# A change to a kernel

A Trainium2 kernel in raw Bass. Each change is traced through the code before it is run; then its result is given, and at the end why.

## The inputs

From the reference program:

~~~python
D_MODEL = 1024
BATCH = 1
SEQ = 1024
DEPTH = 2
CHUNK = 64
N_MIXERS = 2
EPS = 1e-6
SGU_BLOCK = 128
GMLP_HIDDEN = 2 * D_MODEL
SGU_GROUPS = 8
SGU_GROUP_DIM = GMLP_HIDDEN // SGU_GROUPS
N_HEADS = 16
HEAD_DIM = D_MODEL // N_HEADS
LEFT_CHUNKS = 8
BAND = (LEFT_CHUNKS + 1) * CHUNK
REL_MIN = -(CHUNK - 1)
REL_MAX = 128
N_REL = REL_MAX - REL_MIN + 1
D_FF = -(-(8 * D_MODEL) // (3 * 256)) * 256
N_A = (DEPTH + 1) // 2
N_B = DEPTH // 2
kernel_name = "hybrid_gmlp_chunkattn_trunk"
_drawn_inputs = setup_inputs
def setup_inputs(seed: int = 0) -> dict:
    key = jax.random.key(seed)
    ks = jax.random.split(key, 16)
    f32 = jnp.float32
    def nrm(k, shape, scale):
        return jax.random.normal(k, shape, f32) * scale
    return {
        "x": jax.random.normal(ks[0], (BATCH, SEQ, D_MODEL), f32),
        "norm_mix_g": 1.0 + nrm(ks[1], (DEPTH, D_MODEL), 0.05),
        "norm_ffn_g": 1.0 + nrm(ks[2], (DEPTH, D_MODEL), 0.05),
        "final_g": 1.0 + nrm(ks[3], (D_MODEL,), 0.05),
        "a_w_in": nrm(ks[4], (N_A, D_MODEL, 2 * GMLP_HIDDEN), D_MODEL ** -0.5),
        "a_v_gain": 1.0 + nrm(ks[5], (N_A, GMLP_HIDDEN), 0.05),
        "a_w_s": nrm(ks[6], (N_A, SGU_GROUPS, SGU_BLOCK, SGU_BLOCK), 0.5 * SGU_BLOCK ** -0.5),
        "a_b_s": 1.0 + nrm(ks[7], (N_A, SGU_GROUPS, SGU_BLOCK), 0.1),
        "a_w_out": nrm(ks[8], (N_A, GMLP_HIDDEN, D_MODEL), GMLP_HIDDEN ** -0.5),
        "b_w_qkv": nrm(ks[9], (N_B, D_MODEL, 3 * N_HEADS * HEAD_DIM), D_MODEL ** -0.5),
        "b_rel_bias": nrm(ks[10], (N_B, N_HEADS, N_REL), 0.5),
        "b_w_out": nrm(ks[11], (N_B, N_HEADS * HEAD_DIM, D_MODEL), (N_HEADS * HEAD_DIM) ** -0.5),
        "ffn_w_gate": nrm(ks[12], (DEPTH, D_MODEL, D_FF), D_MODEL ** -0.5),
        "ffn_w_up": nrm(ks[13], (DEPTH, D_MODEL, D_FF), D_MODEL ** -0.5),
        "ffn_w_down": nrm(ks[14], (DEPTH, D_FF, D_MODEL), D_FF ** -0.5),
    }
def setup_inputs(seed=0):
    import zlib
    import numpy as np
    out = dict(_drawn_inputs(seed))
    spreads = {}
    factors = {'a_v_gain': 4.039}
    for name, (base, spread) in spreads.items():
        noise = np.random.default_rng([zlib.crc32(name.encode()), seed]).standard_normal(out[name].shape)
        drawn = base * np.exp(spread * noise) if base else spread * noise
        out[name] = __import__('jax').numpy.asarray(drawn.astype(out[name].dtype))
    for name, factor in factors.items():
        out[name] = (out[name] * factor).astype(out[name].dtype)
    return out
~~~

## The kernel

This version passes the check below. Parts that the changes do not touch are left out, as marked.

~~~python
from contextlib import ExitStack
import concourse.bass as bass
from concourse import mybir
F32 = mybir.dt.float32
F32R = mybir.dt.float32r
ALU = mybir.AluOpType
ACT = mybir.ActivationFunctionType
P = 128
SEQ = 1024
D = 1024
KT = D // P
HALF = SEQ // 2
NH2 = SEQ // HALF
UNIT = 1024
CHUNK = 64
EPS = 1e-6
GMLP = 2 * D
GROUPS = 8
GDIM = GMLP // GROUPS
BLOCKS = SEQ // P
CB = GMLP // 512
HEADS = 16
HD = D // HEADS
PAIRS = HEADS // 2
LEFT = 8 * CHUNK // P
WIN = (LEFT + 1) * P
N_REL = 192
SHIFT = P
SPLIT = 512 - SHIFT
REV = WIN + P - 1
MASKED = -1e30
D_FF = 2816
CHUNKS = D_FF // (2 * P)
Y_DVE = 5
RAW = 2
RING = 6
U_V = CB * 4
U_G = GROUPS * 4
U_F = CHUNKS * 6
U_B = PAIRS * 4
B_V, B_G = 0, U_V
B_F1 = B_G + U_G
B_B = B_F1 + U_F
B_F2 = B_B + U_B
UNITS = B_F2 + U_F
def ge(eng, sem, value):
    if isinstance(value, int) and value <= 0:
        return
    eng.wait_ge(sem, value)
def repeat(eng, n, body):
    body(0, True, False)
    with eng.Fori(1, n - 1) as it:
        body(it, False, False)
    body(n - 1, False, True)
def trunk(nc, x_t, gains, v_gain, w_s_t, b_s, rel_rev, ident_d, w_units, out_t):
    v_scratch = nc.dram_tensor("v_scratch", [BLOCKS, P, GMLP], F32).ap()
    rel_scratch_t = nc.dram_tensor("rel_scratch", [HEADS, REV], F32)
    rel_scratch = rel_scratch_t.ap()
    with ExitStack() as ctx:
        def sb(name, shape, dt=F32, at=ctx):
            return at.enter_context(nc.sbuf_tensor(name, shape, dt))
        def sem(name):
            return ctx.enter_context(nc.semaphore(name))
        bank = [ctx.enter_context(nc.psum_tensor(f"bank{i}", [P, 512], F32)) for i in range(4)]
        scores = ctx.enter_context(nc.psum_tensor("scores", [P, 1024], F32))
        probs_t = ctx.enter_context(nc.psum_tensor("probs_t", [P, 1024], F32))
# ... lines 67 to 87 left out
        rowmax = sb("rowmax", [P, 3])
        negmax = sb("negmax", [P, 3])
        rowsum = sb("rowsum", [P, 3])
        rowinv = sb("rowinv", [P, 3])
        with ExitStack() as a:
            y_hi = sb("y_hi", [P, 2, SEQ], F32R, a)
# ... lines 94 to 110 left out
        v2 = sb("v2", [P, BLOCKS, 2, P], F32R)
        bias = sb("bias", [P, 2, WIN])
        prob = [sb(f"prob{i}", [P, WIN]) for i in range(3)]
        pt_hi += [sb("pt_hi1", [P, 2 * WIN // P, P], F32R)]
        pt_lo += [sb("pt_lo1", [P, 2 * WIN // P, P], F32R)]
# ... lines 116 to 140 left out
            def __init__(self, name):
                self.mm = sem(name + "_mm")
                self.act = sem(name + "_act")
                self.full = sem(name + "_full")
                self.hi = sem(name + "_hi")
                self.lo = sem(name + "_lo")
                self.down = sem(name + "_down")
                self.added = sem(name + "_added")
        hid = {"G": Hidden("g"), "F1": Hidden("f1"), "F2": Hidden("f2")}
        p_done, p_read = sem("p_done"), sem("p_read")
        p_hi = sem("p_hi")
        qk_done, biased, neg_done, exp_done = sem("qk_done"), sem("biased"), sem("neg_done"), sem("exp_done")
        inv_done, normed, t_done = sem("inv_done"), sem("normed"), sem("t_done")
        pt_hi_done, pt_lo_done, pv_done = sem("pt_hi_done"), sem("pt_lo_done"), sem("pv_done")
        o_hi_done, o_lo_done = sem("o_hi_done"), sem("o_lo_done")
        o_moved, o_added = sem("o_moved"), sem("o_added")
        bias_in, bias_masked, k2_zero = sem("bias_in"), sem("bias_masked"), sem("k2_zero")
# ... lines 158 to 160 left out
        def r32(ap):
            return ap.bitcast(F32)
        def toks(h):
            return slice(h * HALF, (h + 1) * HALF)
        NORMS = ["load", "G", "F1", "B", "F2"]
        def x_final(eng, n, h, k):
            before = NORMS[n]
            if before == "load":
                eng.wait_ge(x_in[h][k], 16)
            elif before == "B":
                eng.wait_ge(p_read, p_number(PAIRS - 1, f"out{h}", k) + 1)
            else:
                its = GROUPS if before == "G" else CHUNKS
                eng.wait_ge(hid[before].added, 16 * (its - 1) + 8 * h + k + 1)
        def sums(n, h):
            return atmp[0] if (n, h) == (3, 0) else acc
        def square_buffer(n, h, k):
            return atmp[1 if (n, h) == (3, 0) else k % 2]
        def mean_bank(n, h):
            return bank[4 + h] if NORMS[n] in ("load", "B") else bank[4 * h]
        def out_events(name, lo, hi):
            return [((name, n), n % 2) for n in range(lo, hi)]
# ... lines 183 to 195 left out
        before = {(pair, event): max([m for m in range(n) if plan[m][2] == b], default=-1)
                  for n, (pair, event, b) in enumerate(plan)}
        bank_of = {(pair, event): bank[b] for pair, event, b in plan}
        P_BODY = len(order[1])
        def by_pair(table, it, event):
            if isinstance(it, int):
                return table[it, event]
            assert all(table[pair, event] == table[1, event] + (pair - 1) * P_BODY for pair in range(1, PAIRS - 1))
            return it * P_BODY + (table[1, event] - P_BODY)
        def p_number(it, what, i=0):
            return by_pair(number, it, (what, i))
        def p_bank(it, what, i=0):
            return bank_of[it if isinstance(it, int) else 1, (what, i)]
# ... lines 209 to 211 left out
        NEXT_Q = [{8: (0,), 9: (1, 2), 11: (3, 4), 13: (5, 6), 14: (7,)}, {16: (0,), 17: (1, 2), 18: (3, 4), 19: (5,)}]
        LAG = 3
        STEPS = 16 + LAG + 1
        def step(s):
            return 2 * (s // 4) + s % 2, s % 4 // 2
        def window(s):
            return max(0, LEFT - step(s)[0]) * P
        def pt_tiles(pt, s):
            return pt[s // 2 % 2][:, s % 2 * (WIN // P) + window(s) // P:(s % 2 + 1) * (WIN // P), :]
        def flipped(ap):
            return ap.rearrange("p (t c) -> p t c", c=P)[:, :, ::-1]
        def tiled(ap):
            return ap.rearrange("p (t c) -> p t c", c=P)
        def rows_of(head):
            return slice(head * HD, (head + 1) * HD)
        def v2_part(h, lo):
            quarters = v2[:, 4 * h:4 * h + 4, :, :].rearrange("p t a (b c) -> p t (a b) c", c=HD)
            return quarters[:, :, 1:3, :] if lo else quarters[:, :, 0::3, :]
        def by_head(ap):
            return ap[:, :].rearrange("p (t a c) -> p t a c", t=4, a=2)
# ... lines 232 to 234 left out
            def unit(u, r, split):
                ge(sp, w_split, split)
                src = w_units[u] if isinstance(u, int) else w_units[bass.ds(u, 1), :, :].rearrange("u p n -> (u p) n")
                sp.dma_start(raw[r][:, :], src).then_inc(raw_in[r], 16)
            def load_x(h):
                for k in range(KT):
                    sp.dma_start(x[:, k, toks(h)], x_t[k][:, toks(h)]).then_inc(x_in[h][k], 16)
# ... lines 242 to 265 left out
        def _(pool):
            def split(u, r, loads, slot):
                pool.wait_ge(raw_in[r], loads)
                pool.sem_inc(taken)
                pool.tensor_scalar(w_hi[slot][:, :], raw[r][:, :], 1.0, 1.0, ALU.mult, ALU.mult).then_inc(w_split, 1)
                pool.wait_ge(w_split, u * 2 + 1)
                pool.tensor_tensor(w_lo[slot][:, :], raw[r][:, :], r32(w_hi[slot][:, :]),
                                   ALU.subtract).then_inc(w_split, 1)
            def units(base, count, per, used, peeled=1):
                def one(it):
                    for s in range(per):
                        used(it, s)
                        split(it * per + (base + s), (base + s) % RAW,
                              it * (16 * per // RAW) + 16 * ((base + s) // RAW + 1), s)
                for it in range(peeled):
                    one(it)
                with pool.Fori(peeled, count) as it:
                    one(it)
            def used_v(it, s):
                if s < 3:
                    ge(pool, v_used, it * 3 + (s - 2))
                else:
                    ge(pool, v_done, it * 8)
            def used_g(it, s):
                if isinstance(it, int):
                    pool.wait_ge(v_done, CB * BLOCKS)
                elif s < 2:
                    pool.wait_ge(hid["G"].mm, it * 4 + (s - 1))
                else:
                    pool.wait_ge(hid["G"].down, it * 16)
            def used_f(name):
                def used(it, s):
                    if not isinstance(it, int):
                        if s < 4:
                            pool.wait_ge(hid[name].mm, it * 4 + (s // 2 - 1))
# ... lines 301 to 310 left out
            def used_b(it, s):
                if isinstance(it, int) and it == 0:
                    pool.wait_ge(hid["F1"].mm, 4 * CHUNKS - 1 + s // 2)
                elif isinstance(it, int):
                    last = [number[0, ("q first", 1)], number[0, ("k", 1)], number[0, ("v", 1)], number[0, ("q", 1)]][s]
                    pool.wait_ge(p_done, last + 1)
                else:
                    last = p_number(1, *[("out1p", 7), ("k", 1), ("v", 1), ("q", 1)][s])
                    pool.wait_ge(p_done, it * P_BODY + (last + 1 - 2 * P_BODY))
# ... lines 320 to 336 left out
        def _(pe):
            def product(out, lhs, rhs, start, stop, signal=None):
                (lh, ll), (rh, rl) = lhs, rhs
                pe.matmul(out, lh, rh, start=start, stop=False)
                pe.matmul(out, lh, rl, start=False, stop=False)
                last = pe.matmul(out, ll, rh, start=False, stop=stop)
                if signal is not None:
                    last.then_inc(signal, 1)
            def w(slot, lo, hi):
                return w_hi[slot][:, lo:hi], w_lo[slot][:, lo:hi]
            def hn(k, sl):
                return hn_hi[:, k, sl], hn_lo[:, k, sl]
            def project(outs, slot, unit, h, norm, signal=None, hooks=(), each=False):
                pe.wait_ge(w_split, (unit + (len(outs) - 1)) * 2 + 2)
                for k in range(KT):
                    pe.wait_ge(hn_done, 16 * norm + 8 * h + k + 1)
                    for i, out in enumerate(outs):
                        product(out, w(slot + i, k * P, (k + 1) * P), hn(k, toks(h)), k == 0, k == KT - 1,
                                signal if k == KT - 1 and (each or i == len(outs) - 1) else None)
                    for at, hook in hooks:
                        if at == k:
                            hook()
            def mean(n, h):
                pe.wait_ge(acc_done, 7 * (NH2 * n + h) + 7)
                pe.matmul(mean_bank(n, h)[:, :], ones[:, :], sums(n, h)[:, :], start=True, stop=True).then_inc(mean_done, 1)
            def v_block(it, first, last):
                for th in range(NH2):
                    for j in range(4):
                        if first and th == 0 and j == 3:
                            mean(0, 1)
                        pe.wait_ge(w_split, it * 8 + (2 * j + 2))
                        for kk in range(2):
                            k = 2 * j + kk
                            pe.wait_ge(hn_done, 8 * th + k + 1)
                            for t in range(4 * th, 4 * th + 4):
                                if k == 0:
                                    ge(pe, v_gelu, it * 8 + (t - 7))
                                end = t == 4 * th + 3 and kk == 1 and th == 1 and j < 3
                                product(bank[t][:, :], hn(k, slice(t * P, (t + 1) * P)), w(j, kk * 512, kk * 512 + 512),
                                        k == 0, k == KT - 1, v_done if k == KT - 1 else v_used if end else None)
            def hidden(name, u0, per, it, last, norm, event, hi, lo, hooks):
                s = hid[name]
                def make(j):
                    h, f = divmod(j, 2)
                    ge(pe, s.full, it * 4 + (j - 1))
                    event(it, h, f, s, hooks.get(j, ()))
                def share(h, n, f):
                    d = 8 * h + n
                    slot = per - 2 + f
                    if f == 0:
                        ge(pe, s.added, it * 16 + (d - 3))
                    product(bank[4 + d % 4][:, :], w(slot, n * P, (n + 1) * P),
                            (hi[:, f, toks(h)], lo[:, f, toks(h)]), f == 0, f == 1, s.down if f == 1 else None)
                def down(h, ahead=0):
# ... lines 391 to 399 left out
                    for n in range(KT):
                        for f in range(2 if n >= ahead else 0):
                            share(h, n, f)
                        if n < ahead:
                            share(h, n, 1)
                if not last:
                    for j in range(4):
                        make(j)
# ... lines 408 to 413 left out
                    def mean_0():
                        pe.wait_ge(s.full, it * 4 + 3)
                        mean(norm + 1, 0)
# ... lines 417 to 419 left out
            def gmlp_event(it, h, f, s, hooks):
                def u(f):
                    pe.wait_ge(v_gelu, (CB - 1) * BLOCKS + 2 * f + 2)
                    project([bank[2 * f + 1][:, :]], f, it * 4 + (B_G + f), h, 0, None, hooks)
                start = isinstance(it, int) and it == 0 and h == 0
                if not start:
                    u(f)
                elif f == 0:
# ... lines 428 to 430 left out
                pe.wait_ge(ws_lo_done, it + 1)
                ch = slice(f * P, (f + 1) * P)
                for t in range(4):
                    product(bank[2 * f][:, t * P:(t + 1) * P], (v_hi[h][:, t, ch], v_lo[h][:, t, ch]),
                            (ws_hi[:, :], ws_lo[:, :]), True, True, s.mm if t == 3 else None)
            def ffn_event(u0, norm):
                def event(it, h, f, s, hooks):
                    project([bank[2 * f][:, :], bank[2 * f + 1][:, :]], 2 * f, it * 6 + (u0 + 2 * f), h, norm, s.mm, hooks)
                return event
            def fill(it, what, i=0):
                ge(pe, p_read, by_pair(before, it, (what, i)) + 1)
                return p_bank(it, what, i)
            def part(it, what, h, k, unit, slot):
                if k == 0:
                    fill(it, what, h)
                    pe.wait_ge(w_split, unit * 2 + 2)
                product(p_bank(it, what, h)[:, :], w(slot, k * P, (k + 1) * P), hn(k, toks(h)), k == 0, k == KT - 1,
                        p_done if k == KT - 1 else None)
            def out_product(it, name, n, slot):
                out = fill(it, name, n)
                if name == "out1p":
                    pe.wait_ge(o_lo_done, it * 2)
                product(out[:, :], w(slot, n * P, (n + 1) * P), (o_hi[:, :], o_lo[:, :]), True, True, p_done)
            def scores_of(it, s):
# ... lines 455 to 458 left out
                ge(pe, biased, it * 16 + s)
                off = window(s)
                tq = slice(i * P, (i + 1) * P)
                parts = ([(off, SPLIT)] if off < SPLIT else []) + [(max(off, SPLIT), WIN)]
                for at, to in parts:
                    tk = slice((i - LEFT) * P + at, (i - LEFT) * P + to)
                    out = scores[:, SHIFT + at:SHIFT + to]
                    pe.matmul(out, q2[:, head, tq], k2_hi[:, head, tk], start=True, stop=False)
                    mm = pe.matmul(out, q2[:, head, tq], k2_lo[:, head, tk], start=False, stop=True)
                mm.then_inc(qk_done, 1)
            def transpose_probs(it, s):
                i = step(s)[0]
                pe.wait_ge(normed, it * 16 + (s + 1))
                ge(pe, pt_lo_done, it * 16 + s)
                for j in range(max(0, LEFT - i), LEFT + 1):
                    t = pe.transpose(probs_t[:, j * P:(j + 1) * P], prob[s % 3][:, j * P:(j + 1) * P], ident[:, :])
                t.then_inc(t_done, 1)
            def values(it, c):
# ... lines 477 to 482 left out
                for key, q, n in both + ([(i - LEFT, 0, 1)] if i >= LEFT else []) + [(i + 1, 1, 1)]:
                    tiles = WIN // P
                    at = q * tiles + key - (i + q - LEFT)
                    cols = slice((2 * head + q) * P, (2 * head + q + n) * P)
                    out = bank[3][:, cols]
                    if n == 2:
                        out = tiled(out)
                    parts = [pt[c % 2][:, at:at + tiles:tiles - 1, :] if n == 2 else pt[c % 2][:, at, :]
                             for pt in (pt_hi, pt_lo)]
                    pe.matmul(out, v2[:, key, head, :], parts[0], start=head == 0 and key == both[0][0] and n == 2, stop=False)
                    mm = pe.matmul(out, v2[:, key, head, :], parts[1], start=False, stop=head == 1 and q == 1)
                    if q == 1:
                        mm.then_inc(pv_done, 1)
            def attention(it, first, last):
# ... lines 497 to 506 left out
                for m in range(STEPS):
# ... lines 508 to 513 left out
                    if m in (1, 3):
# ... lines 515 to 519 left out
                        tr.then_inc(p_done, 1)
                    for h in range(NH2 if not last else 0):
                        for k in NEXT_Q[h].get(m, ()):
                            part(it, "q", h, k, u + 3, 3)
                    if m >= 5 and m % 2 == 1:
                        values(it, (m - 5) // 2)
                    for n in OUT1P.get(m, ()) if not first else ():
                        out_product(it, "out1p", n, 0)
                    for n in OUT0.get(m, ()):
# ... lines 529 to 531 left out
                        out_product(it, "out0", n, 3 if last else 0)
                if not last:
                    for k in range(6, KT):
                        part(it, "q", 1, k, u + 3, 3)
# ... lines 536 to 545 left out
            def gmlp(it, first, last):
                hidden("G", B_G, 4, it, last, 0, gmlp_event, y_hi, y_lo, {})
            repeat(pe, GROUPS, gmlp)
            def ffn1(it, first, last):
                hooks = {1: ((1, lambda: mean(1, 1)),)} if first else {}
                hidden("F1", B_F1, 6, it, last, 1, ffn_event(B_F1, 1), h_hi, h_lo, hooks)
# ... lines 552 to 554 left out
            def ffn2(it, first, last):
                def hook():
                    mean(3, 1)
                def banks_free():
                    pe.wait_ge(p_read, p_number(PAIRS - 1, "out1", 7) + 1)
                hooks = {0: ((KT - 1, banks_free),), 1: ((2, hook),)} if first else {}
                hidden("F2", B_F2, 6, it, last, 3, ffn_event(B_F2, 3), h_hi, h_lo, hooks)
# ... lines 562 to 564 left out
        def _(act):
            def square(n, h, k):
                x_final(act, n, h, k)
                halves = NH2 * n + h
                if k == 0:
                    ge(act, mean_done, halves)
                    dst = sums(n, h)
                else:
                    ge(act, acc_done, 7 * halves + max(0, k - (1 if (n, h) == (3, 0) else 2)))
                    dst = square_buffer(n, h, k)
                act.activation(dst[:, :], x[:, k, toks(h)], ACT.Square).then_inc(sq_done, 1)
            def std(n, h):
                act.wait_ge(mean_done, NH2 * n + h + 1)
                act.activation(rstd[h][:, :], mean_bank(n, h)[:, :], ACT.Sqrt, bias=eps[:, 0:1]).then_inc(std_done, 1)
            def squares(n, h, lo=0):
                for k in range(lo, KT):
                    square(n, h, k)
            def hi_tiles(n, h, lo=0, hi=KT):
                for k in range(lo, hi if n < 4 else 0):
                    act.wait_ge(hn_full, 16 * n + 8 * h + k + 1)
                    act.activation(hn_hi[:, k, toks(h)], full[k % 2][:, :], ACT.Copy).then_inc(hn_hi_done, 1)
            def last_half(n, event_3):
                squares(n, 0)
                if n == 1:
                    event_3()
                std(n, 0)
                if n > 1:
                    event_3()
                hi_tiles(n, 0)
                squares(n, 1)
                std(n, 1)
            vst = [atmp[0], atmp[1], full[0], full[1]]
            def v_block(it, first, last):
                for t in range(BLOCKS):
                    r = t % 4
                    act.wait_ge(v_done, it * 8 + (t + 1))
                    ge(act, v_ssq, it * 8 + (t - 3))
                    if not (first and t < 4):
                        act.wait_ge(v_out[r], it * 32 + 16 * (t // 4))
                    act.activation(vst[r][:, :], bank[t][:, :], ACT.Gelu_apprx_tanh).then_inc(v_gelu, 1)
                    act.wait_ge(v_gelu, it * 8 + (t + 1))
                    dst = v_scratch[t][:, it * 512:(it + 1) * 512] if isinstance(it, int) \
                        else v_scratch[t][:, bass.ds(it * 512, 512)]
                    act.dma_start(dst, vst[r][:, :]).then_inc(v_out[r], 16)
            def load_v(g, h):
                cols = slice(g * GDIM, (g + 1) * GDIM) if isinstance(g, int) else bass.ds(g * GDIM, GDIM)
                act.dma_start(v_raw[h][:, :, :], v_scratch[4 * h:4 * h + 4, :, cols].rearrange("t p n -> p t n")
                              ).then_inc(v_in[h], 16)
            def load_ws(g):
                if isinstance(g, int):
                    w_src, b_src = w_s_t[g], b_s[g:g + 1, :]
                else:
                    w_src = w_s_t[bass.ds(g, 1), :, :].rearrange("g q p -> (g q) p")
                    b_src = b_s[bass.ds(g, 1), :]
                act.dma_start(ws_raw[:, :], w_src).then_inc(ws_in, 16)
                act.dma_start(bs[:, :], b_src.broadcast_to([P, P])).then_inc(ws_in, 16)
            def hi_of_event(s, it, j, dst):
                act.wait_ge(s.full, it * 4 + (j + 1))
                h, f = divmod(j, 2)
                act.activation(dst[:, f, toks(h)], full[f][:, :], ACT.Copy).then_inc(s.hi, 1)
            def v_his(it, h):
                act.wait_ge(v_in[h], (it + 1) * 16)
                ge(act, hid["G"].mm, it * 4 + (2 * h - 2))
                for t in range(4):
                    act.activation(v_hi[h][:, t, :], v_raw[h][:, t, :], ACT.Copy,
                                   scale=rv[:, 4 * h + t:4 * h + t + 1]).then_inc(vs_hi, 1)
            def gmlp(it, first, last):
                s = hid["G"]
                if not last:
                    for h in range(NH2):
                        act.wait_ge(vs_lo, it * 8 + (4 * h + 4))
                        load_v(it + 1, h)
                act.wait_ge(ws_masked, it + 1)
                ge(act, s.mm, it * 4)
                act.activation(ws_hi[:, :], ws_raw[:, :], ACT.Copy).then_inc(ws_hi_done, 1)
                def event(j):
                    f = j % 2
                    act.wait_ge(s.mm, it * 4 + (j + 1))
                    act.activation(atmp[f][:, :], bank[2 * f + 1][:, :], ACT.Gelu_apprx_tanh).then_inc(s.act, 1)
                    hi_of_event(s, it, j, y_hi)
                    if f == 1 and not last:
                        v_his(it + 1, j // 2)
                for j in range(3):
                    event(j)
                if last:
                    last_half(1, lambda: event(3))
                    return
                event(3)
                act.wait_ge(ws_lo_done, it + 1)
                load_ws(it + 1)
            def ffn(name, n):
                def one(it, first, last):
                    s = hid[name]
                    def event(j):
                        f = j % 2
                        act.wait_ge(s.mm, it * 4 + (j + 1))
                        act.activation(atmp[f][:, :], bank[2 * f][:, :], ACT.Silu).then_inc(s.act, 1)
                        hi_of_event(s, it, j, h_hi)
                    for j in range(4):
                        if last and j == 3:
                            last_half(n, lambda: event(3))
                        else:
                            event(j)
                        if first and j == 0:
                            hi_tiles(n - 1, 1)
                return one
            def load_bias(pair):
                act.dma_start(bias[:, :, :], bass.AP(rel_scratch_t, pair * (2 * REV), [[1, P], [REV, 2], [1, WIN]])
                              ).then_inc(bias_in, 16)
            def p_hi_part(it, what, i, dst, src=None, scale=1.0):
                act.wait_ge(p_done, p_number(it, what, i) + 1)
                act.activation(dst, src if src is not None else p_bank(it, what, i)[:, :], ACT.Copy,
                               scale=scale).then_inc(p_hi, 1)
            def attention(it, first, last):
                def query_hi(it, h, name="q"):
                    act.wait_ge(p_done, p_number(it, name, h) + 1)
                    for head in range(2):
                        op = act.activation(flipped(q2[rows_of(head), head, toks(h)]),
                                            tiled(p_bank(it, name, h)[rows_of(head), :]), ACT.Copy, scale=HD ** -0.5)
                    op.then_inc(p_hi, 1)
                def key_hi(h):
                    act.wait_ge(p_done, p_number(it, "k", h) + 1)
                    for to in range(2):
                        for head in range(2):
                            op = act.activation(k2_hi[rows_of(head if to == 0 else 1 - head), head, toks(h)],
                                                p_bank(it, "k", h)[rows_of(head), :], ACT.Copy)
                    op.then_inc(p_hi, 1)
                def o_move(tiles):
                    act.wait_ge(pv_done, it * 8 + (2 * tiles + 2))
                    ge(act, o_added, it * 8 + 2 * tiles)
                    for head in range(2):
                        act.activation(o_side[rows_of(head), :], bank[3][rows_of(1 - head), head * 2 * P:(head + 1) * 2 * P],
                                       ACT.Copy).then_inc(o_moved, 1)
                if first:
                    load_bias(0)
                    query_hi(-1, 0)
                    key_hi(0)
                    hi_tiles(2, 1)
                    query_hi(0, 1, "q first")
                else:
                    key_hi(0)
                key_hi(1)
                for m in range(STEPS):
                    if 0 <= m - 1 < 16:
                        s = m - 1
                        c = slice(s % 3, s % 3 + 1)
                        act.wait_ge(inv_done, it * 16 + (s + 1))
                        act.activation(prob[s % 3][:, window(s):], prob[s % 3][:, window(s):], ACT.Copy,
                                       scale=rowinv[:, c]).then_inc(normed, 1)
                    if m < 16:
                        off = window(m)
                        c = slice(m % 3, m % 3 + 1)
                        act.wait_ge(neg_done, it * 16 + (m + 1))
                        act.activation(prob[m % 3][:, off:], prob[m % 3][:, off:], ACT.Exp, bias=negmax[:, c],
                                       accum_out=rowsum[:, c]).then_inc(exp_done, 1)
                    if 0 <= m - LAG < 16:
                        s = m - LAG
                        act.wait_ge(t_done, it * 16 + (s + 1))
                        ge(act, pv_done, it * 8 + (s // 2 - 1))
                        act.activation(pt_tiles(pt_hi, s), tiled(probs_t[:, window(s):WIN]), ACT.Copy
                                       ).then_inc(pt_hi_done, 1)
                    if m in (1, 3):
                        p_hi_part(it, "vt", m // 2, v2_part(m // 2, False), by_head(p_bank(it, "vt", m // 2)))
                    if m == 15 and not last:
                        load_bias(it + 1)
                    if m in (7, 11, 15, 19):
                        o_move((m - 7) // 4)
                    if m in (11, 19):
                        act.wait_ge(o_added, it * 8 + (4 if m == 11 else 8))
                        if m == 19 or not first:
                            act.wait_ge(p_done, p_number(it, "out0" if m == 19 else "out1p", 7) + 1)
                        act.activation(flipped(o_hi[:, :]), tiled(o_full[:, :]), ACT.Copy).then_inc(o_hi_done, 1)
                    if m == 14 and not last:
                        query_hi(it, 0)
                    if m >= 13 and last:
                        square(3, 0, m - 13)
                if not last:
                    query_hi(it, 1)
                else:
                    squares(3, 0, 7)
                    std(3, 0)
                    hi_tiles(3, 0)
                    squares(3, 1)
                    std(3, 1)
            act.wait_ge(consts, 1)
            for h in range(NH2):
                squares(0, h)
                std(0, h)
                hi_tiles(0, h)
            act.wait_ge(hn_done, 16)
            repeat(act, CB, v_block)
            act.wait_ge(v_sum, CB)
            act.activation(rv[:, :], ssq[:, :], ACT.Sqrt, bias=eps[:, 0:1], scale=1.0 / GMLP).then_inc(rv_std, 1)
            for r in range(4):
                act.wait_ge(v_out[r], 2 * CB * 16)
            act.wait_ge(rel_out, 16)
            for h in range(NH2):
                load_v(0, h)
            load_ws(0)
            act.wait_ge(rv_done, 1)
            for h in range(NH2):
                v_his(0, h)
            repeat(act, GROUPS, gmlp)
            repeat(act, CHUNKS, ffn("F1", 2))
            repeat(act, PAIRS, attention)
            repeat(act, CHUNKS, ffn("F2", 4))
        @block.vector
        def _(dve):
            def add_squares(n, h, k):
                base = 7 * (NH2 * n + h)
                dve.wait_ge(sq_done, 8 * (NH2 * n + h) + k + 1)
                ge(dve, acc_done, base + k - 1)
                dve.tensor_tensor(sums(n, h)[:, :], sums(n, h)[:, :], square_buffer(n, h, k)[:, :],
                                  ALU.add).then_inc(acc_done, 1)
            def inverse(n, h, between=lambda: None):
                dve.wait_ge(std_done, NH2 * n + h + 1)
                for piece in range(2):
                    cols = slice(piece * HALF // 2, (piece + 1) * HALF // 2)
                    dve.reciprocal(rstd[h][:, cols], rstd[h][:, cols]).then_inc(rstd_done, 1)
                    if piece == 0:
                        between()
                dve.wait_ge(rstd_done, 2 * (NH2 * n + h) + 2)
            def tile_full(n, h, k):
                e = 16 * n + 8 * h + k
                if h or k >= 2:
                    dve.wait_ge(hn_done, e - 1)
                dve.scalar_tensor_tensor(full[k % 2][:, :], x[:, k, toks(h)], gain[:, n, k:k + 1], rstd[h][:, :],
                                         ALU.mult, ALU.mult).then_inc(hn_full, 1)
            def tile_lo(n, h, k):
                dve.wait_ge(hn_hi_done, 16 * n + 8 * h + k + 1)
                dve.tensor_tensor(hn_lo[:, k, toks(h)], full[k % 2][:, :], r32(hn_hi[:, k, toks(h)]),
                                  ALU.subtract).then_inc(hn_done, 1)
            def tiles(n, h):
                for k in range(KT + 1):
                    if k < KT:
                        tile_full(n, h, k)
                    if k:
                        tile_lo(n, h, k - 1)
            def sum_squares(n, h, add=lambda k: None):
                for k in range(KT + 1):
                    if k < KT:
                        add(k)
                    if k > 1:
                        add_squares(n, h, k - 1)
            def tile_ops(n, h):
                ops = [lambda: tile_full(n, h, 0)]
                for k in range(1, KT):
                    ops.append(lambda k=k: tile_full(n, h, k))
                    ops.append(lambda k=k: tile_lo(n, h, k - 1))
                return ops + [lambda: tile_lo(n, h, KT - 1)]
            def last_half(s, it, n, add, event_3):
                sum_squares(n, 0, lambda k: add(0, k))
                if n == 1:
                    event_3()
                    inverse(n, 0, lambda: add(1, 0))
                    add(1, 1)
                else:
                    inverse(n, 0)
                    event_3()
                if n == 4:
                    sum_squares(4, 1, lambda k: add(1, k))
                    inverse(4, 1)
                    return
                dve.wait_ge(s.lo, it * 4 + 4)
                ops = tile_ops(n, 0)
                for k in range(KT):
                    ops[k]()
                    if n > 1 or k > 1:
                        add(1, k)
                for op in ops[KT:]:
                    op()
                sum_squares(n, 1)
                inverse(n, 1)
            vst = [atmp[0], atmp[1], full[0], full[1]]
            def v_block(it, first, last):
                for t in range(BLOCKS):
                    dve.wait_ge(v_gelu, it * 8 + (t + 1))
                    ge(dve, v_ssq, it * 8 + t)
                    if t == 0:
                        ge(dve, v_sum, it * 1)
                    dve.tensor_tensor_reduce(mixed[:, :], vst[t % 4][:, :], vst[t % 4][:, :], 1.0, 0.0, ALU.mult,
                                             ALU.add, ssq_part[:, t:t + 1]).then_inc(v_ssq, 1)
                dve.wait_ge(v_ssq, it * 8 + 8)
                dve.tensor_tensor(ssq[:, :], ssq[:, :], ssq_part[:, :], ALU.add).then_inc(v_sum, 1)
            def split_product(s, it, j, lo, hi_part, in1, up):
                h, f = divmod(j, 2)
                ge(dve, s.lo, it * 4 + (j - 1))
                dve.tensor_tensor(full[f][:, :], up, in1, ALU.mult).then_inc(s.full, 1)
                dve.wait_ge(s.hi, it * 4 + (j + 1))
                dve.tensor_tensor(lo[:, f, toks(h)], full[f][:, :], r32(hi_part[:, f, toks(h)]),
                                  ALU.subtract).then_inc(s.lo, 1)
            def adds(s, it):
                def add(h, n):
                    d = 8 * h + n
                    dve.wait_ge(s.down, it * 16 + (d + 1))
                    dve.tensor_tensor(x[:, n, toks(h)], bank[4 + d % 4][:, :], x[:, n, toks(h)],
                                      ALU.add).then_inc(s.added, 1)
                return add
            def all_adds(s, it):
                add = adds(s, it)
                for h in range(NH2):
                    for k in range(KT):
                        add(h, k)
            def v_los(it, h, tiles):
                for t in tiles:
                    dve.wait_ge(vs_hi, it * 8 + (4 * h + t + 1))
                    dve.scalar_tensor_tensor(v_lo[h][:, t, :], v_raw[h][:, t, :], rv[:, 4 * h + t:4 * h + t + 1],
                                             r32(v_hi[h][:, t, :]), ALU.mult, ALU.subtract).then_inc(vs_lo, 1)
            def gmlp(it, first, last):
                s = hid["G"]
                dve.wait_ge(ws_in, (it + 1) * 32)
                dve.memset(ws_raw[CHUNK:P, 0:CHUNK], 0.0).then_inc(ws_masked, 1)
                dve.wait_ge(ws_hi_done, it + 1)
                dve.tensor_tensor(ws_lo[:, :], ws_raw[:, :], r32(ws_hi[:, :]), ALU.subtract).then_inc(ws_lo_done, 1)
                def event(j):
                    f = j % 2
                    dve.wait_ge(s.mm, it * 4 + (j + 1))
                    ge(dve, s.full, it * 4 + j)
                    g_col = vgain[:, 2 * it + f:2 * it + f + 1] if isinstance(it, int) else vgain[:, bass.ds(it * 2 + f, 1)]
                    dve.scalar_tensor_tensor(tiled(mixed[:, :]), tiled(bank[2 * f][:, :]), g_col,
                                             bs[:, None, :].broadcast_to([P, 4, P]), ALU.mult, ALU.add).then_inc(mix_done, 1)
                    dve.wait_ge(mix_done, it * 4 + (j + 1))
                    dve.wait_ge(s.act, it * 4 + (j + 1))
                    split_product(s, it, j, y_lo, y_hi, atmp[f][:, :], mixed[:, :])
                event(0)
                event(1)
                if not last:
                    v_los(it + 1, 0, range(4))
                event(2)
                if last:
                    last_half(s, it, 1, adds(s, it), lambda: event(3))
                    return
                event(3)
                add = adds(s, it)
                for h in range(NH2):
                    for k in range(KT):
                        add(h, k)
                        if k % 4 == 3:
                            v_los(it + 1, 1, [2 * h + k // 4])
            def ffn(name, n):
                def one(it, first, last):
                    s = hid[name]
                    def event(j):
                        f = j % 2
                        dve.wait_ge(s.act, it * 4 + (j + 1))
                        split_product(s, it, j, h_lo, h_hi, atmp[f][:, :], bank[2 * f + 1][:, :])
                    for j in range(3):
                        event(j)
                        if first and j == 0:
                            dve.wait_ge(s.lo, 1)
                            tiles(n - 1, 1)
                            dve.wait_ge(hn_done, 16 * n)
                    if last:
                        last_half(s, it, n, adds(s, it), lambda: event(3))
                        if n == 4:
                            for k in range(Y_DVE):
                                dve.scalar_tensor_tensor(x[:, k, toks(1)], x[:, k, toks(1)], gain[:, 4, k:k + 1],
                                                         rstd[1][:, :], ALU.mult, ALU.mult).then_inc(y_full, 1)
                    else:
                        event(3)
                        all_adds(s, it)
                return one
            def p_lo_part(it, what, i, number, dst, hi_part, src=None):
                src = src if src is not None else p_bank(it, what, i)[:, :]
                dve.wait_ge(p_hi, it * 6 + (2 + number))
                dve.tensor_tensor(dst, src, hi_part, ALU.subtract).then_inc(p_read, 1)
            def query_lo(it, h, name="q", number=None):
                dve.wait_ge(p_hi, it * 6 + (2 + 5 + h) if number is None else number)
                for head in range(2):
                    op = dve.scalar_tensor_tensor(flipped(q2[rows_of(1 - head), head, toks(h)]),
                                                  tiled(p_bank(it, name, h)[rows_of(head), :]), HD ** -0.5,
                                                  flipped(r32(q2[rows_of(head), head, toks(h)])), ALU.mult, ALU.subtract)
                op.then_inc(p_read, 1)
            def mask_bias(it):
                dve.wait_ge(bias_in, (it + 1) * 16)
                dve.memset(bias[CHUNK:P, :, WIN - CHUNK:WIN], MASKED).then_inc(bias_masked, 1)
                dve.memset(bias[0:CHUNK, :, 0:CHUNK], MASKED).then_inc(bias_masked, 1)
            def attention(it, first, last):
                def out_add(name, h, n):
                    dve.wait_ge(p_done, p_number(it, name, n) + 1)
                    dve.tensor_tensor(x[:, n, toks(h)], p_bank(it, name, n)[:, :], x[:, n, toks(h)],
                                      ALU.add).then_inc(p_read, 1)
                def v_copy(h):
                    dve.wait_ge(p_done, p_number(it, "v", h) + 1)
                    dve.tensor_copy(atmp[h][:, :], p_bank(it, "v", h)[:, :]).then_inc(p_read, 1)
                def keys_lo(h, number):
                    dve.wait_ge(p_hi, it * 6 + (2 + number))
                    for head in range(2):
                        rows = rows_of(head)
                        op = dve.tensor_tensor(k2_lo[rows, head, toks(h)], p_bank(it, "k", h)[rows, :],
                                               r32(k2_hi[rows, head, toks(h)]), ALU.subtract)
                    op.then_inc(p_read, 1)
                def o_add(tiles):
                    ge(dve, o_hi_done, it * 2 + tiles // 2)
                    dve.wait_ge(o_moved, it * 8 + (2 * tiles + 2))
                    for head in range(2):
                        rows = rows_of(head)
                        dve.tensor_tensor(o_full[rows, tiles % 2 * 2 * P:(tiles % 2 + 1) * 2 * P],
                                          bank[3][rows, head * 2 * P:(head + 1) * 2 * P], o_side[rows, :],
                                          ALU.add).then_inc(o_added, 1)
                if first:
                    query_lo(-1, 0, "q", 1)
                    keys_lo(0, 0)
                    v_copy(0)
                    tiles(2, 1)
                    query_lo(0, 1, "q first", 3)
                    keys_lo(1, 2)
                    for head in range(2):
                        dve.memset(r32(k2_lo[rows_of(1 - head), head, :]), 0.0).then_inc(k2_zero, 1)
                    mask_bias(0)
                else:
                    for h in range(NH2):
                        keys_lo(h, 1 + h)
                    v_copy(0)
                for m in range(STEPS):
                    if 0 <= m - 1 < 16:
                        s = m - 1
                        c = slice(s % 3, s % 3 + 1)
                        dve.wait_ge(exp_done, it * 16 + (s + 1))
                        dve.reciprocal(rowinv[:, c], rowsum[:, c]).then_inc(inv_done, 1)
                    if m < 16:
                        off = window(m)
                        c = slice(m % 3, m % 3 + 1)
                        dve.wait_ge(qk_done, it * 16 + (m + 1))
                        if m == 0:
                            dve.wait_ge(bias_masked, it * 2 + 2)
                        ge(dve, t_done, it * 16 + (m - 2))
                        dve.sem_inc(step_begun)
                        dve.tensor_tensor_reduce(prob[m % 3][:, off:], scores[:, SHIFT + off:SHIFT + WIN],
                                                 bias[:, step(m)[1], off:], 1.0, -3.0e38, ALU.add, ALU.max,
                                                 rowmax[:, c]).then_inc(biased, 1)
                        dve.wait_ge(biased, it * 16 + (m + 1))
                        dve.tensor_scalar(negmax[:, c], rowmax[:, c], -1.0, None, ALU.mult).then_inc(neg_done, 1)
                    if 0 <= m - LAG < 16:
                        s = m - LAG
                        dve.wait_ge(pt_hi_done, it * 16 + (s + 1))
                        dve.tensor_tensor(pt_tiles(pt_lo, s), tiled(probs_t[:, window(s):WIN]),
                                          r32(pt_tiles(pt_hi, s)), ALU.subtract).then_inc(pt_lo_done, 1)
                    if m >= 15 and last:
                        add_squares(3, 0, m - 14)
                    if m in (2, 3):
                        h = m - 2
                        p_lo_part(it, "vt", h, 3 + h, v2_part(h, True), r32(v2_part(h, False)),
                                  by_head(p_bank(it, "vt", h)))
                    if m == 2:
                        v_copy(1)
                    if m == 14 and not last:
                        query_lo(it, 0)
                    for n in OUT1P.get(m, ()) if not first else ():
                        out_add("out1p", 1, n)
                    if m in (7, 11, 15, 19):
                        o_add((m - 7) // 4)
                    if m in (11, 19):
                        dve.wait_ge(o_hi_done, it * 2 + (1 if m == 11 else 2))
                        dve.tensor_tensor(flipped(o_lo[:, :]), tiled(o_full[:, :]), flipped(r32(o_hi[:, :])),
                                          ALU.subtract).then_inc(o_lo_done, 1)
                    for n in OUT0.get(m, ()):
                        out_add("out0", 0, n)
                if not last:
                    mask_bias(it + 1)
                    query_lo(it, 1)
                    return
                for k in (6, 7):
                    add_squares(3, 0, k)
                for k in range(2):
                    out_add("out1", 1, k)
                inverse(3, 0)
                ops = tile_ops(3, 0)
                for k in range(2, KT):
                    ops.pop(0)()
                    out_add("out1", 1, k)
                for op in ops:
                    op()
                sum_squares(3, 1)
                inverse(3, 1)
            dve.memset(ones[:, :], 1.0 / D)
            dve.memset(eps[:, :], EPS)
            dve.memset(ssq[:, :], 0.0)
            dve.drain().then_inc(consts, 1)
            sum_squares(0, 0)
            dve.wait_ge(rel_in, 16)
            lead = WIN - P - 1
            dve.tensor_copy(rel_pad[:, 0:lead], rel[:, 0:1].broadcast_to([HEADS, lead])).then_inc(rel_padded, 1)
            dve.tensor_copy(rel_pad[:, lead:lead + N_REL], rel).then_inc(rel_padded, 1)
            dve.tensor_copy(rel_pad[:, lead + N_REL:], rel[:, N_REL - 1:N_REL].broadcast_to([HEADS, REV - lead - N_REL])
                            ).then_inc(rel_padded, 1)
            dve.wait_ge(small_in, 48)
            for h in range(NH2):
                if h == 1:
                    sum_squares(0, 1)
                inverse(0, h)
                tiles(0, h)
            repeat(dve, CB, v_block)
            dve.wait_ge(rv_std, 1)
            dve.reciprocal(rv[:, :], rv[:, :]).then_inc(rv_done, 1)
            dve.wait_ge(rv_done, 1)
            for h in range(NH2):
                v_los(0, h, range(4))
            repeat(dve, GROUPS, gmlp)
            repeat(dve, CHUNKS, ffn("F1", 2))
            repeat(dve, PAIRS, attention)
            repeat(dve, CHUNKS, ffn("F2", 4))
def kernel(x, norm_mix_g, norm_ffn_g, final_g, a_w_in, a_v_gain, a_w_s, a_b_s, a_w_out, b_w_qkv, b_rel_bias,
           b_w_out, ffn_w_gate, ffn_w_up, ffn_w_down):
    import numpy as np
    import concourse.bacc as bacc
    from concourse.bass_utils import run_bass_kernel_spmd
    def tile_of(w, n):
        return w[:, n * P:(n + 1) * P].reshape(KT, P, P).transpose(1, 0, 2).reshape(P, UNIT)
    def rows_of(w, n):
        return w[n * P:(n + 1) * P, :]
    a = [np.asarray(t) for t in (a_w_in, a_w_out, b_w_qkv, b_w_out, ffn_w_gate, ffn_w_up, ffn_w_down)]
    w_in, w_out, w_qkv, w_o = (t[0] for t in a[:4])
    gate, up, down = a[4:]
    units = np.empty((UNITS, P, UNIT), np.float32)
    at = 0
    def put(unit):
        nonlocal at
        units[at] = unit
        at += 1
    for cb in range(CB):
        for j in range(4):
            v = w_in[2 * j * P:(2 * j + 2) * P, GMLP + cb * 512:GMLP + (cb + 1) * 512]
            put(v.reshape(2, P, 512).transpose(1, 0, 2).reshape(P, UNIT))
    for g in range(GROUPS):
        put(tile_of(w_in, 2 * g)), put(tile_of(w_in, 2 * g + 1))
        put(rows_of(w_out, 2 * g)), put(rows_of(w_out, 2 * g + 1))
    def ffn(i):
        for c in range(CHUNKS):
            for f in (2 * c, 2 * c + 1):
                put(tile_of(gate[i], f)), put(tile_of(up[i], f))
            put(rows_of(down[i], 2 * c)), put(rows_of(down[i], 2 * c + 1))
# ... lines 1097 to 1117 left out
    ins = [nc.dram_tensor(name + "_in", t.shape, F32, kind="ExternalInput").ap() for name, t in arrays.items()]
    out = nc.dram_tensor("out_t", (KT, P, SEQ), F32, kind="ExternalOutput").ap()
# ... lines 1120 to 1123 left out
~~~

## The check

Each version is built for the chip and then run in the instruction-level simulator with its race detector on. The run must end, and the outputs must be finite and agree with the reference within bounds. A version can fail by a data race, a semaphore race, a deadlock, NaN or inf, wrong values, a read of memory that it has not written, or a refusal by the build. The simulator fills memory that was never written with NaN and refuses most reads of bytes that still belong to an earlier tile.

## Change 1, to the kernel above

~~~diff
--- before.py
+++ after.py
@@ -707,15 +707,10 @@
                 for m in range(STEPS):
                     if 0 <= m - 1 < 16:
                         s = m - 1
+                        off = window(s)
                         c = slice(s % 3, s % 3 + 1)
-                        act.wait_ge(inv_done, it * 16 + (s + 1))
-                        act.activation(prob[s % 3][:, window(s):], prob[s % 3][:, window(s):], ACT.Copy,
-                                       scale=rowinv[:, c]).then_inc(normed, 1)
-                    if m < 16:
-                        off = window(m)
-                        c = slice(m % 3, m % 3 + 1)
-                        act.wait_ge(neg_done, it * 16 + (m + 1))
-                        act.activation(prob[m % 3][:, off:], prob[m % 3][:, off:], ACT.Exp, bias=negmax[:, c],
+                        act.wait_ge(neg_done, it * 16 + (s + 1))
+                        act.activation(prob[s % 3][:, off:], prob[s % 3][:, off:], ACT.Exp, bias=negmax[:, c],
                                        accum_out=rowsum[:, c]).then_inc(exp_done, 1)
                     if 0 <= m - LAG < 16:
                         s = m - LAG
@@ -723,9 +718,15 @@
                         ge(act, pv_done, it * 8 + (s // 2 - 1))
                         act.activation(pt_tiles(pt_hi, s), tiled(probs_t[:, window(s):WIN]), ACT.Copy
                                        ).then_inc(pt_hi_done, 1)
+                    if 0 <= m - 2 < 16:
+                        s = m - 2
+                        c = slice(s % 3, s % 3 + 1)
+                        act.wait_ge(inv_done, it * 16 + (s + 1))
+                        act.activation(prob[s % 3][:, window(s):], prob[s % 3][:, window(s):], ACT.Copy,
+                                       scale=rowinv[:, c]).then_inc(normed, 1)
                     if m in (1, 3):
                         p_hi_part(it, "vt", m // 2, v2_part(m // 2, False), by_head(p_bank(it, "vt", m // 2)))
-                    if m == 15 and not last:
+                    if m == 16 and not last:
                         load_bias(it + 1)
                     if m in (7, 11, 15, 19):
                         o_move((m - 7) // 4)
@@ -977,8 +978,8 @@
                         keys_lo(h, 1 + h)
                     v_copy(0)
                 for m in range(STEPS):
-                    if 0 <= m - 1 < 16:
-                        s = m - 1
+                    if 0 <= m - 2 < 16:
+                        s = m - 2
                         c = slice(s % 3, s % 3 + 1)
                         dve.wait_ge(exp_done, it * 16 + (s + 1))
                         dve.reciprocal(rowinv[:, c], rowsum[:, c]).then_inc(inv_done, 1)
~~~

### Trace

**1. The hunks.**
- ACT loop, first hunk: the normalise of m-1 and the Exp of m leave the head of step m. The Exp now handles s = m-1. It touches `prob[s % 3]`, `negmax`, `rowsum`, `neg_done` and `exp_done`.
- ACT loop, second hunk: the normalise is placed after the `pt_hi` copy with s = m-2. It touches `inv_done`, `rowinv`, `prob[s % 3]` and `normed`. `load_bias(it + 1)` moves from m == 15 to m == 16 (`bias`, `bias_in`).
- DVE loop: the reciprocal handles s = m-2 instead of m-1 (`exp_done`, `rowsum`, `rowinv`, `inv_done`).

**2. Are all 16 steps still covered?** `STEPS = 16 + LAG + 1` = 20, so m runs 0..19. The Exp runs at m = 1..16, s = 0..15. Normalise and reciprocal run at m = 2..17, s = 0..15. Each of `exp_done`, `inv_done` and `normed` still gains 16 per pair. The waits use `it * 16 + (s + 1)` with s reassigned in each block, and `off = window(s)` sits next to its use. No count drifts across the Fori body.

**3. Do three `prob` slots still suffice?** At m = 5, DVE writes slot 2, Exp(4) works on slot 1 and normalise(3) on slot 0. Slot 2 last held s = 2. Its reuse is guarded by `ge(dve, t_done, it * 16 + (m - 2))` = 3, so transposes 0..2 are complete. Transpose 2 itself waited for `normed` 3. For general m the guard covers m-3, the slot's previous owner. Three live stages fit.

**4. Wrap between pairs.** Step 15 uses slot 0, and so does m = 0 of the next pair. The guard there is `t_done >= it*16 - 2`, which covers only s ≤ 13. Could the new write hit slot 0 before transpose 15? DVE at m = 18 of the old pair waits `pt_hi_done` for s = 15, and ACT issued that copy after `act.wait_ge(t_done, it * 16 + (s + 1))`. Transpose 15 is therefore complete before DVE leaves the old loop. At m = 1, slot 1 last held s = 13, covered the same way.

**5. The small columns.** `negmax[m%3]` is rewritten by DVE at m, and its earlier reader is Exp(m-3). The chain exp_done → inv_done → normed → t_done reaches the guard of step 3. `rowsum[s%3]` is rewritten by Exp(s) after `neg_done` s+1. Reciprocal(s-3) is complete by then, because normalise(s-3) waited for it and transpose(s-3) followed. `rowinv[s%3]` is written by reciprocal(s) behind `exp_done` s+1, hence behind biased(s), hence behind normalise(s-3). `rowmax` keeps its wait on `biased` before the negation, and its previous reader neg(m-3) lies on the same chain. At s = 0 the writers are biased(0), neg(0), Exp(0), reciprocal(0), each waited on before its result is read. Operands keep their engines and memory.

**6. Does a cycle arise in the opening steps?** ACT at m = 0 does nothing. DVE m = 0 produces neg 0. ACT m = 1 runs Exp(0). DVE m = 1 has no reciprocal; it makes biased(1) with `t_done` ≥ -1, skipped by `ge`. DVE m = 2 opens with reciprocal(0), waiting on Exp(0) from ACT m = 1. ACT m = 2 runs Exp(1) on neg 1 from DVE m = 1, then normalise(0) on inv 0. DVE m = 3 waits `t_done` ≥ 1, and `normed` 1 already exists. The vt copy at ACT m = 1 now follows Exp(0), which needs only DVE m = 0.

**7. A middle step.** The PE lines of `attention` that place scores and transposes are left out. Printed waits constrain them: `transpose_probs` needs `pt_lo_done` through s-1, which DVE makes at its step s+2. At m = 7, DVE's `o_add` needs `o_moved`, which needs `pv_done` 2, from `values(it, 1)` at PE m = 7. If transpose 6 preceded that call, it would need pt_lo 5 from DVE m = 8, and the passing version would hang. So transposes before the call reach at most s = 5. Does the changed ACT supply `normed` 6 before `o_move`? Yes: normalise(5) is at m = 7, placed above both the vt copy and `o_move`. Before it ACT waits on neg 6 (DVE m = 6), on `t_done` for s = 4, and on `pv_done` 1 from values(0) at PE m = 5. Transpose 4 needs normalise(4) at ACT m = 6 and pt_lo 3 at DVE m = 6. inv 5 comes at the head of DVE m = 7 and needs Exp(5), which ACT ran at m = 6. Nothing points forward.

**8. m = 3 and m = 11.** At m = 3 ACT does Exp(2), pt_hi(0), normalise(1), vt 1. DVE m = 3 does reciprocal(1), biased(3), pt_lo(0), then waits `p_hi`. At m = 11 `o_hi` waits `o_added`, whose DVE step needs only Exp(9), pt_hi(8) and the preceding `o_move`. All come earlier in ACT's order.

**9. The `bias` overwrite.** The last reader is biased(15). ACT issues the load at m = 16 after Exp(15), whose wait is `neg_done >= it*16 + 16`. That value implies `biased` 16, so the DMA cannot overtake the read. Keeping m == 15 would have put it behind neg 14 only, and the move restores the order. DVE waits for `bias_in` in `mask_bias(it + 1)` after its loop, and its remaining steps do not need the new bias.

**10. ACT work that may have leaned on the old, later `neg_done`.** `query_hi(it, 0)` at m = 14 overwrites query tiles 0..3, read by scores 0..7. ACT has now waited neg through s = 13, which is enough. `query_hi(it, 1)` after the loop follows neg 15. `key_hi` comes later still. The vt write to `v2` at m = 1 is behind the old pair's last `o_move`, with `pv_done` at its full 8.

**11. The last pair's squares.** At m = 15 ACT runs square 2, waiting for one add beyond the earlier halves. DVE makes it as `add_squares(3, 0, 1)` at m = 15, needing square 1 from ACT m = 14. DVE m = 15 otherwise needs Exp(13) from ACT m = 14 and pt_hi(12), issued earlier in ACT m = 15. At m = 19, square 6 needs add 5 from the same DVE step. No cycle.

**12. PSUM banks.** Exp and normalise touch SBUF only. `probs_t` keeps the order transpose, ACT copy, DVE subtract, next transpose through `t_done`, `pt_hi_done` and `pt_lo_done`. The Trainium skill page on PSUM calls for a semaphore guard per bank and quadrant, and these waits are intact. `scores` is still rewritten only after `biased`.

**13. Weighing.** The arithmetic per step is unchanged; only the software-pipeline distance grows by one. The riskiest access is the `bias` reload against DVE's last read, closed by the wait on `neg_done` before Exp(15). Next is reuse of `prob`, closed by `t_done >= m - 2`. The remaining doubt is the left-out PE placement, bounded in step 7. The forecast is that the version will pass.

Verdict before the run: it passes the check (chance of passing: 93 in 100).

### Result

The version passed the check.

## Why change 1 passed

A near version failed with a data race:

~~~text
RaceCondition: Single-core race (core 0)
WRITE(bias) without proper synchronization with prior op READ(bias) which is DVE instruction #891, but this WRITE is only synchronized with DVE instructions through #890. The current op is SDMA packets on HWDGE queue of Activation (qActDynamicHW) engines 0,1,2,3,4,5,6,7,8,9,10,11,12,13,14,15 (#65 on engine 0).
[cut]
~~~

From that version to this one:

~~~diff
--- before.py
+++ after.py
@@ -727,5 +727,5 @@
                     if m in (1, 3):
                         p_hi_part(it, "vt", m // 2, v2_part(m // 2, False), by_head(p_bank(it, "vt", m // 2)))
-                    if m == 15 and not last:
+                    if m == 16 and not last:
                         load_bias(it + 1)
                     if m in (7, 11, 15, 19):
~~~

The easiest place to break was the `bias` reload. Its last reader in a pair is DVE's `tensor_tensor_reduce` at m = 15, which ends in `.then_inc(biased, 1)`. The passing kernel before the change ran Exp(15) on ACT at m = 15, so `act.wait_ge(neg_done, it * 16 + (m + 1))` placed `load_bias(it + 1)` behind that read.

Change 1 makes ACT's m = 15 run Exp(14), which waits for 15 of the pair's `neg_done`. The wait for the sixteenth comes at m = 16. With `if m == 16 and not last:` the load follows it. DVE issues that negation after `dve.wait_ge(biased, it * 16 + (m + 1))`, so the read has completed.

The near version differs only in `m == 15`, and the message reports WRITE(bias) against DVE instruction #891, synchronized through #890. ACT's newest DVE wait there is `inv_done` 14, for reciprocal(13), the last DVE compute instruction before the m = 15 bias read; only waits and `dve.sem_inc(step_begun)` stand between them. Likely #890 is that reciprocal and #891 that read; the message prints only the numbers.

The deciding rule comes from the code and the message: where the last read is another engine's compute instruction, the DMA's issuing queue must have waited on a value that implies the last read is complete.

On a chip. No chip run of this version is shown, and a pass in the simulator leaves that open.

The trace in hindsight. The forecast was right. Step 9 decided it, and the near version's race confirms its main point.

Step 9's "behind neg 14 only" is false: at m = 15 ACT has also waited `inv_done` 14, set by reciprocal(13) after neg 14, yet still before the bias read.

Step 8's "needs only Exp(9), pt_hi(8) and the preceding `o_move`" is false: DVE m = 11 also waits `qk_done` 12 and `t_done` 9. The latter needs normalise(8), from ACT m = 10, so no cycle follows. Step 11's list for DVE m = 15 leaves out the same two waits, there `qk_done` 16 and `t_done` 13. The latter needs normalise(12), from ACT m = 14, so its conclusion stands.

Step 7 rested on the left-out part of `attention`, bounding PE's order from the passing kernel. The pass settles that doubt about deadlock for the simulator.

When a compute step that carries a wait is moved one trip later in a software pipeline, check each later DMA on that queue that overwrites a buffer another engine reads: some value waited on by then must still imply the buffer's last read.
